# A change to a kernel

A Trainium2 kernel in raw Bass. Each change is traced through the code before it is run; then its result is given, and at the end why.

## The inputs

From the reference program:

~~~python
D_MODEL = 2048
BATCH = 1
SEQ = 256
DEPTH = 1
N_MEM = 256
D_MIX = 2 * D_MODEL
D_SSD = D_MIX // 2
D_SC = D_MIX - D_SSD
SSD_HEADDIM = 64
SSD_HEADS = D_SSD // SSD_HEADDIM
SSD_GROUPS = 4
SSD_STATE = 128
SSD_CONV = 4
SSD_CHUNK = 256
D_XBC = D_SSD + 2 * SSD_GROUPS * SSD_STATE
DT_MIN = 1e-3
DT_MAX = 1e-1
SC_CONV = 3
SC_GROUPS = 16
XA_HEADS = 4
XA_HEADDIM = 128
D_XA = XA_HEADS * XA_HEADDIM
D_FF = ((8 * D_MODEL + 3 * 256 - 1) // (3 * 256)) * 256
NORM_EPS = 1e-5
D_IN_PROJ = D_SSD + D_XBC + SSD_HEADS + 3 * D_SC
IN_SPLITS = [D_SSD,
             D_SSD + D_XBC,
             D_SSD + D_XBC + SSD_HEADS,
             D_SSD + D_XBC + SSD_HEADS + D_SC,
             D_SSD + D_XBC + SSD_HEADS + 2 * D_SC]
D_MIX_2 = D_MODEL
D_POOL = D_MIX_2 // 4
D_HYENA = 3 * D_MIX_2 // 8
D_GMLP = D_MIX_2 - D_POOL - D_HYENA
POOL_WINDOWS = (2, 4, 8, 16)
N_POOL_GROUPS = len(POOL_WINDOWS)
POOL_GROUP_DIM = D_POOL // N_POOL_GROUPS
HYENA_GROUP_DIM = 128
CHUNK = 128
def setup_inputs(seed=0):
    out = dict(first_inputs(seed))
    for name, value in second_inputs(seed + 1).items():
        if name != "x":
            out[name + "_2"] = value
    return out
def setup_inputs(seed=0):
    import zlib
    import numpy as np
    out = dict(_drawn_inputs(seed))
    spreads = {}
    factors = {'ssd_conv_b': 3.171,
     'd_skip': 6.956,
     'ssd_norm': 4.543,
     'sc_norm': 4.616,
     'mem_norm': 8.0,
     'norm_xa': 8.0,
     'norm_ffn': 4.46,
     'pool_b_2': 6.734,
     'hy_short_b_2': 8.0,
     'hy_filt_freq1_2': 8.0,
     'hy_filt_freq2_2': 23.059,
     'gm_ln_g_2': 3.082,
     'gm_ln_b_2': 8.0,
     'ffn_conv_b_2': 5.179,
     'norm_ffn_2': 3.046}
    for name, (base, spread) in spreads.items():
        noise = np.random.default_rng([zlib.crc32(name.encode()), seed]).standard_normal(out[name].shape)
        drawn = base * np.exp(spread * noise) if base else spread * noise
        out[name] = __import__('jax').numpy.asarray(drawn.astype(out[name].dtype))
    for name, factor in factors.items():
        out[name] = (out[name] * factor).astype(out[name].dtype)
    return out
~~~

## The kernel

This version passes the check below. Parts that the changes do not touch are left out, as marked.

~~~python
import concourse.bass as bass
from concourse import mybir
F32 = mybir.dt.float32
F32R = mybir.dt.float32r
ALU = mybir.AluOpType
ACT = mybir.ActivationFunctionType
AX = mybir.AxisListType
D = 2048
FT = 44
UN = 1024
NRAW = 4
NW = 4
AHEAD = 3
SC = 128.0 ** -0.5
PARAMS = [
    ("norm_mix", 16), ("conv_w", 96), ("conv_b", 24), ("ssd_norm", 16), ("d_skip", 16),
    ("sc_w", 48), ("sc_norm", 16), ("mem_norm", 16), ("norm_xa", 16), ("norm_ffn", 16),
    ("norm_final", 16), ("norm_mix_2", 16), ("pool_b", 4), ("pool_scale", 4), ("hy_w", 54),
    ("hy_b", 18), ("hy_skip", 6), ("norm_ffn_2", 16), ("fc_w", 264), ("fc_b", 88),
    ("dt_bias", 1), ("a_log", 1), ("f_b1", 1), ("f_fr1", 1), ("f_b2", 1),
    ("f_fr2", 1), ("rcnt", 64),
]
POFF = {}
# ... lines 24 to 27 left out
NPAR = _o
MAP = {}
# ... lines 30 to 35 left out
NWORDS = _o
class Col:
    def __init__(self, n, kind, i, src, c, groups, X, w, kn, ph, pair):
        self.n, self.kind, self.i, self.src, self.c = n, kind, i, src, c
        self.groups, self.X, self.w, self.kn, self.ph = groups, X, w, kn, ph
        self.pair = n % 2 if pair is None else pair
        self.before = None
class Waits:
    def __init__(self, e):
        self.e, self.passed = e, {}
    def wait_ge(self, sem, n):
        if self.passed.get(id(sem), 0) < n:
            self.e.wait_ge(sem, n)
            self.passed[id(sem)] = n
EVAC = ("k", "u", "c", "b", "bc", "xs", "z", "q", "gate", "up", "hv", "hx1", "hx0", "pool", "gu")
CONV = {"c": 3, "bc": 4, "xs": 4, "hv": 3, "hx1": 3, "hx0": 3, "gate2": 3, "up2": 3}
def columns():
    cols, units = [], []
    def add(kind, i, src, c, groups, X, ph, w=256, kn=4, pair=None, run=True):
        col = Col(len(cols), kind, i, src, c, list(groups), X, w, kn, ph, pair)
        col.before = ([None] + [d for d in cols if d.pair == col.pair])[-1]
        cols.append(col)
        if run:
            units.extend((col, g) for g in col.groups)
        return col
# ... lines 61 to 120 left out
    def turned(kind, chunk, wd, ph):
        for c in range(4):
            add(kind, c, wd, c, [k // 2 for k in chunk[::2]], "F1", ph, w=512, kn=2, pair=c if c > 1 else None)
# ... lines 124 to 139 left out
COLS, UNITS = columns()
NU = len(UNITS)
def of(kind):
    return [c for c in COLS if c.kind == kind]
def convs(col):
    return CONV.get(col.kind + "2" if col.kind in ("gate", "up") and col.ph == 4 else col.kind, 0)
# ... lines 146 to 173 left out
EVN, CVN, RTN, RDN, PREV = tables()
U_OSC = [[c for c in COLS if c.src == "w_osc"][7].last, [c for c in COLS if c.src == "w_osc"][-1].last]
U_OSSD = [c for c in COLS if c.src == "w_ossd"][-1].last
U_X1 = [max(c.last for c in COLS if c.X == "1" and c.ph == ph) for ph in range(5)]
U_O = [c for c in COLS if c.src == "w_o"][-1].last
U_O0 = [c for c in COLS if c.src == "w_o"][0].first
U_DOWN = [[c for c in COLS if c.src == w] for w in ("w_down", "w_down_2")]
U_OUT2 = [c for c in COLS if c.src == "w_out_2"][-1].last
SSD0 = {}
def slot_reader(f, kt):
    if kt < 16:
        return U_O if f == 0 else U_OUT2
    return [c for c in U_DOWN[f] if c.groups[0] * c.kn <= kt - 16 < (c.groups[-1] + 1) * c.kn][-1].last
def schedule():
    at = {}
    def put(s, piece, i):
        at.setdefault(s, []).append((piece, i))
# ... lines 191 to 209 left out
    def root(step, ni, d=(0, 1, 1, 2)):
        put(step, "nfin", ni)
        put(step + d[0], "nroot", ni)
        put(step + d[1], "nfinb", ni)
        put(step + d[2], "nbc", ni)
        put(step + d[3], "ntr", ni)
        put(step + d[3] + 1, "nrs", ni)
    root(10, 0)
    for st in range(2):
# ... lines 219 to 227 left out
    for c in COLS:
# ... lines 229 to 358 left out
        if c.kind == "gate" and c.i == 0:
            s = U_O + 1
            put(s, "fload", 0)
            put(s + 6, "fw3", 0)
            put(s + 5, "fz1m", 0)
            put(s + 9, "fz1", 0)
            put(s + 12, "fz2m", 0)
            put(s + 13, "fz2", 0)
            put(s + 14, "fzs", 0)
            for n in range(6):
                put(s + 16 + 3 * (n // 3), "fhm", n)
                put(s + 17 + 3 * (n // 3) + n % 3 // 2, "fh", n)
            for st in range(2):
                put(s + 22 + st, "fsum", st)
            for n in range(8):
                put(s + 26 + 3 * (n // 4), "fkm", n)
                put(s + 27 + 3 * (n // 4) + n % 4 // 2, "fk", n)
        if c.kind in ("hv", "hx1", "hx0"):
            put(es + 1, "conv", c)
        if c.kind == "hv" and c.i == 0:
            put(c.first, "bload", 0)
        if c.kind == "hx1":
            put(e + 3, "zmul", c)
        if c.kind == "hx1" and c.i == 2:
            for n in range(4):
                put(e + 2 + 2 * (n // 2), "ztm", n)
                put(e + 3 + 2 * (n // 2), "zt", n)
            for n, d in enumerate((4, 4, 6, 6, 6, 6, 8, 8)):
                put(e + d, "zfm", n)
                put(e + d + (2 if n == 5 else 1), "zf", n)
            for n, d in enumerate((9, 11, 14, 16)):
                put(e + d, "zk", n)
            for hf, d in ((0, 13), (1, 18)):
                put(e + d, "zc", hf)
                for i in range(3):
                    put(e + d + 2, "zim", 3 * hf + i)
                    put(e + d + 3 + i // 2, "zi", 3 * hf + i)
        if c.kind == "gv":
            put(e + 1, "vgelu", c)
        if c.kind == "gv" and c.i == 1:
            b = e + 8
            for st in range(2):
                put(b + 2 * st, "ln0", st)
# ... lines 402 to 422 left out
ONE = [(k, 0, m) for k in range(8) for m in range(2)]
EVEN = [(k, i, m) for k in range(4) for i in range(2) for m in range(2)]
HEAD = ([(k, i, m) for m in range(2) for k in range(2) for i in range(2)] + [(2, i, m) for m in range(2) for i in range(2)] +
        EVEN[12:])
TWOS = [(k, i, m) for k in range(4) for m in range(2) for i in range(2)]
OTHER = {"nmm", "nmm2", "ntr", "ntr2", "snt", "bmm", "dt5", "cbm", "ssd0", "ssd3", "sn0", "fz1m", "fz2m", "fhm", "fkm", "ztm", "zfm", "zim",
# ... lines 429 to 442 left out
PLAN = schedule()
STEPS = sorted(PLAN)
ORDER = unit_orders()
XCH = ((0, 2), (2, 4), (4, 8), (8, 12), (12, 16))
def halves(u):
    return 4 * u + 4 if u < 2 else u + 7
def program(nc, T_):
    guards = []
    def sem(name):
        g = nc.semaphore(name)
        guards.append(g)
        return g.__enter__()
    BASE = (nc.sbuf_base + 31) // 32 * 32
    slab = nc.sbuf_tensor("slab", [128, NWORDS + 8], F32)
    slab.__enter__()
    def at(name, words, dt=F32, base=None):
        return nc.alloc_sbuf_tensor_at(name, [128, words], dt, offset=4 * MAP[base or name] + BASE)
    hT = at("hT", 4096)
    X1 = at("X1", 8192, F32R)
    XG = at("XG", 8192, F32R)
# ... lines 463 to 472 left out
    RS = at("RS", 512)
    A = at("A", 13824)
    XM = at("XM", 13824, F32R, base="A")
    pguards = [nc.psum_tensor(f"ps{i}", [128, 512], F32) for i in range(8)]
    banks = [g.__enter__() for g in pguards]
# ... lines 478 to 480 left out
    d_par0, d_par, d_ident, d_mask, d_f1, d_f2, d_b2 = (sem("d_" + n) for n in ("par0", "par", "ident", "mask", "f1", "f2", "b2"))
# ... lines 482 to 487 left out
        "bsh", "bsl", "yh", "yl", "oh", "ol", "ph", "pl", "poh", "pol", "hoh", "hol", "guh", "gul"))
    sq, acc, fold, nmm, nsq, nv = (sem(n) for n in ("sq", "acc", "fold", "nmm", "nsq", "nv"))
    sq2, acc2, fold2, nmm2, fA, fv, hA, hP = (sem(n) for n in ("sq2", "acc2", "fold2", "nmm2", "fA", "fv", "hA", "hP"))
    s_ones, s_pad, s_gg, vc = (sem(n) for n in ("ones", "pad", "gg", "vc"))
    d_tok, tsq, nbc, ntr, nrs = [sem(f"d_tok{i}") for i in range(2)], sem("tsq"), sem("nbc"), sem("ntr"), sem("nrs")
    snb, snt, snc = (sem(n) for n in ("snb", "snt", "snc"))
    cG, bG, bsq, bsqV, gn, brA, br = (sem(n) for n in ("cG", "bG", "bsq", "bsqV", "gn", "brA", "br"))
    dtA, dtV, dtP, xbc, cb, cbv, zs = (sem(n) for n in ("dtA", "dtV", "dtP", "xbc", "cb", "cbv", "zs"))
    d_acs, d_bb = sem("d_acs"), [sem(f"d_bb{i}") for i in range(3)]
    sT, sx, sR, sE, sMg, sMv, sY, s4, s5, sS, s6 = (sem(n) for n in (
        "sT", "sx", "sR", "sE", "sMg", "sMv", "sY", "s4", "s5", "sS", "s6"))
    snm, snA, snv, yv = (sem(n) for n in ("snm", "snA", "snv", "yv"))
    qk, sm, dv, ex, pt, ptc, pv = (sem(n) for n in ("qk", "sm", "dv", "ex", "pt", "ptc", "pv"))
    gs, pr = sem("gs"), sem("pr")
    fP, fV, fl, fsA, fsV = sem("fP"), sem("fV"), sem("fl"), sem("fsA"), sem("fsV")
    zm, zP, zA, zfP, zfA, zfV, zkV, zkG, ziP, ziV, hoV = (sem(n) for n in (
        "zm", "zP", "zA", "zfP", "zfA", "zfV", "zkV", "zkG", "ziP", "ziV", "hoV"))
    vg_s, lnV, lnA, lnG, gP, gV, ug, um = (sem(n) for n in ("vg", "lnV", "lnA", "lnG", "gP", "gV", "ug", "um"))
    pV, pP, p2V = (sem(n) for n in ("pV", "pP", "p2V"))
    htP, htA, og, outA, outV = (sem(n) for n in ("htP", "htA", "og", "outA", "outV"))
    def P(name, i=0, p=128):
        return par[0:p, POFF[name] + i:POFF[name] + i + 1]
    def a_(off, n, p=128):
        return A[0:p, off:off + n]
    def tile(i, n=1):
        return Tt[:, 256 * i:256 * (i + n)]
    def EVb(c, i=0, n=1):
        return tile(2 * (c.n % 2) + i, n)
    def Sb(c, i=0, n=1):
        return tile(4 + 2 * (c.n % 2) + i, n)
    def Rb(c, i):
        k = 2 * (c.n % 2) + i
        return Rt[:, 264 * k:264 * k + 264]
    def hp(q, st):
        return hT[:, 1024 * q + 512 * st:1024 * q + 512 * st + 512]
    def ocol(a, st, n=1):
        return vT[:, 160 + a + st:160 + a + st + n]
    gfin = lambda q: a_(4096 + 512 * q, 512)
    def bank(c, i):
        return banks[2 * c.pair + i]
    def dx(k):
        return d_x[[k < b for a, b in XCH].index(True)]
    def hk(k, n=1):
        return hT[:, k * 256:(k + n) * 256]
    def Xhi(X, k):
        return X[:, k * 512:k * 512 + 256]
    def Xlo(X, k):
        return X[:, k * 512 + 256:k * 512 + 512]
    def rsb(ni):
        i = (ni + 1) % 2
        return RS[:, 256 * i:256 * i + 256]
    memT = a_(8192, 4096)
    tok = lambda st: a_(4096 + 2048 * st, 2048)
    MORD = (0, 1, 2, 3, 12, 13, 14, 15, 4, 5, 6, 7, 8, 9, 10, 11)
# ... lines 542 to 547 left out
    XS = lambda j: a_(2048 + 256 * (j % 8), 256)
    ZS = lambda j: a_(4096 + 256 * (j % 8), 256)
    BT = lambda g: a_(6144 + 256 * g, 256)
    CT = lambda g: a_(7168 + 256 * g, 256)
# ... lines 552 to 559 left out
    bb = lambda q: a_(6400 + 512 * q, 512)
    acs_dram = nc.dram_tensor("acs_rows", (16, 512), F32).ap()
    sacc = lambda g: tile(8 + g % 2)
    srs = lambda g: Rt[:, 264 * (4 + g % 2) + 3:264 * (4 + g % 2) + 259]
    vT = tile(12)
    qT = lambda hd: Gf[:, 3072 + 256 * hd:3328 + 256 * hd]
    Pp = lambda hd: Gf[:, 4096 + 512 * hd:4608 + 512 * hd]
    PT = lambda hd: Gf[:, 6144 + 512 * hd:6656 + 512 * hd]
    st_ = lambda hd, st, i: a_(13312 + 16 * hd + 8 * st + i, 1)
    KS = a_(0, 3072).rearrange("p (m c) -> p m c", m=4)
    Fm, IF = a_(3072, 512), a_(3584, 512)
    dec, w3, hf = a_(5888, 1536), a_(7424, 1536), a_(8960, 3072)
    feat, w1, w2 = a_(12032, 256, 33), a_(12288, 64, 33), a_(12352, 128, 64)
    fz, fk_, fz2 = a_(12480, 256, 64), a_(12736, 256), a_(12992, 256)
    w3h, w3l, fzs = XM[:, 4096:5632], XM[:, 7424:8960], XM[:, 13248:13504]
    zT = lambda e_: a_(5888 + 256 * e_, 256)
    x0 = lambda e_: a_(7424 + 256 * e_, 256)
    vg = lambda e_: a_(8960 + 256 * e_, 256)
    ws, bs, wp = a_(10496, 768), a_(11264, 768), a_(12032, 512)
    ce, cones = a_(12544, 280), a_(12832, 256)
    gain2, zt, vt = Gf[:, 0:1536], Gf[:, 2048:3584], Gf[:, 6656:8192]
    zf = [v.rearrange("p (m c) -> p m c", m=4) for v in (Gf[:, 5120:6656], a_(4096, 1536))]
    zd = lambda h2, q: zt[:, 768 * q + 384 * h2:768 * q + 384 * h2 + 384]
    zta, ztb, ztc = (Gf[:, 3584 + 384 * i:3584 + 384 * i + 384] for i in range(3))
    def norm_of(c):
        return 1 if c.kind == "k" else c.ph + 1 if c.ph else 0
    def ev_done(c):
        if c.kind == "r":
            return rP, RTN[c.n]
        if c.kind == "rn":
            return (acc2, c.i) if c.i < 7 else (nmm2, 1)
        return evD, EVN[c.n]
    def s_done(c):
        n = 2 * c.i + 2
        if c.kind == "rn":
            return (acc, 7 * c.ph + c.i) if c.i < 7 else (nmm, c.ph + 1)
        return {"c": (cG, n), "b": (bG, n), "bc": (xbc, n), "xs": (xbc, n + 8), "gate": (pr, n), "up": (pl, n),
                "hx1": (zm, n), "pool": (pV, 7 * n), "gu": (gul, n)}[c.kind]
# ... lines 598 to 611 left out
    def ev_out(c, i):
        if c.kind == "k":
            return kT(2 * c.i + i)
        if c.kind == "u":
            return Uo[i]
        if c.kind == "z":
            return ZS(2 * c.i + i)
        if c.kind == "q":
            return qT(2 * c.i + i)
        if c.kind != "c" and convs(c):
            return Rb(c, i)[:, 3:259]
        return Sb(c, i)
    def conv_out(c, i):
        if c.kind == "c":
            return Co[i]
        if c.kind == "hv":
            return zT(2 * c.i + i)
        if c.kind == "hx0":
            return x0(2 * c.i + i)
        return Sb(c, i)
    def conv_of(c, i):
        n = 2 * c.i + i
        return {"c": (1, "sc_w", 16, n, None), "bc": (0, "conv_w", 24, 16 + n, "conv_b"), "xs": (0, "conv_w", 24, n, "conv_b"),
                "hv": (2, "hy_w", 18, 12 + n, "hy_b"), "hx1": (2, "hy_w", 18, 6 + n, "hy_b"), "hx0": (2, "hy_w", 18, n, "hy_b"),
                "gate": (2, "fc_w", 88, n - 44, "fc_b"), "up": (2, "fc_w", 88, n, "fc_b")}[c.kind]
    def col_of(ni, a, n=2):
        return vT[:, 64 + 8 * ni + a:64 + 8 * ni + a + n]
    def col2(a):
        return vT[:, 112 + a:114 + a]
    def cols_sn(g, a):
        return vT[:, 120 + 8 * g + a:122 + 8 * g + a]
    def sbank(g):
        return banks[7 if g == 3 else 6]
    def sn_at(g, n):
        if g < 2:
            return 5 * g + n
        return 9 + g if n == 1 else 11 + 4 * (g - 2) + n
    def nbank(ni):
        return banks[4 if ni in (2, 4, 5) else 6]
    def spread(ni):
        return tile(8 if ni == 0 else 10 if ni == 1 else 9)
    def norm_gain(ph, k):
        if ph == 3:
            return gg[:, k:k + 1]
        return P({1: "norm_xa", 2: "norm_ffn", 4: "norm_ffn_2"}[ph], k)
    def sq_of(ni, p, c):
        if p == 0:
            return tile(8, 2)
        return Sb(c, 0, 2) if c else tile(4 + 2 * (p % 2), 2)
    def no(ni):
        return ni - (ni > 1)
    RN = {c.ph + 1: [d for d in COLS if d.kind == "rn" and d.ph == c.ph] for c in of("rn")}
    MEAN = 1.0 / D
    EPS = [1e-5, 1e-5, 1e-5, 1e-5, 1e-5, 1e-6, 1e-6]
    def sync(e):
        w = Waits(e)
        def load(u):
            col, g = UNITS[u]
            r = u % NRAW
            if u >= NRAW:
                w.wait_ge(lo, halves(u - NRAW))
            e.dma_start(raw[:, r * UN:(r + 1) * UN], T_[col.src][col.c, g]).then_inc(d_raw[r], 16)
        def loadx(n):
            a, b = XCH[n]
            e.dma_start(hT[:, 256 * a:256 * b], T_["xT"][:, 256 * a:256 * b]).then_inc(d_x[n], 16)
        col, g = UNITS[0]
        for k in range(2):
            e.dma_start(raw[:, 512 * k:512 * k + 512], T_[col.src][col.c, g][:, 512 * k:512 * k + 512]).then_inc(d_part[k], 16)
            if k == 0:
                loadx(0)
# ... lines 682 to 685 left out
        for s in STEPS:
            for piece, i in PLAN[s]:
# ... lines 688 to 712 left out
                if piece == "fload":
# ... lines 714 to 717 left out
                    for dst, name in ((Fm, "dftF"), (dec, "decay")):
                        e.dma_start(dst, T_[name]).then_inc(d_f2, 16)
                if piece == "gload":
                    w.wait_ge(mm, U_OUT2 + 1)
                    e.dma_start(a_(4096, 2048), T_["gfin"].to_broadcast([128, 2048])).then_inc(d_b2, 16)
                if piece == "bload":
                    w.wait_ge(fl, 6)
                    w.wait_ge(fV, 35)
                    w.wait_ge(mm, U_DOWN[0][-1].last + 1)
                    for dst, name in ((IF, "dftI"), (ws, "gm_ws"), (bs, "gm_bs"), (wp, "pool_w"), (gain2, "gm_gb")):
                        e.dma_start(dst, T_[name]).then_inc(d_b2, 16)
        for st, waits, a, b in ((0, ((outA, 2),), 0, 2), (0, ((outV, 2),), 2, 4), (1, ((outV, 3),), 2, 3), (1, ((outA, 3),), 0, 1),
                                (1, ((outV, 4),), 3, 4)):
# ... lines 731 to 737 left out
    def tensor(e):
# ... lines 739 to 816 left out
        def values(i):
            w.wait_ge(ptc, i + 1)
            w.wait_ge(vc, 2 * (i // 2) + 2)
            for mt in range(2):
                t = e.matmul(banks[4 + i][:, 0:256], vv(mt)[:, 128 * i:128 * i + 128], PT(i)[:, 256 * mt:256 * mt + 256],
                             start=(mt == 0), stop=(mt == 1))
            t.then_inc(pv, 1)
        def turn(dst, src, n=128, p=128):
            return e.transpose(dst, src, ident[0:p, 0:p])
        for s in STEPS:
# ... lines 827 to 839 left out
            for piece, i in PLAN[s]:
# ... lines 841 to 885 left out
                if piece == "bmm":
# ... lines 887 to 890 left out
                    e.matmul(banks[4 + j % 2][:, :], onesr, gsh, start=True, stop=False)
                    e.matmul(banks[4 + j % 2][:, :], onesr, gsl, start=False, stop=True).then_inc(gn, 1)
                if piece == "dt5":
                    w.wait_ge(d_ident, 16)
# ... lines 895 to 900 left out
                if piece == "cbm":
# ... lines 902 to 906 left out
                    e.matmul(b[:, 0:256], BT(i)[:, 0:128], CT(i)[:, 0:256], start=True, stop=True)
                    e.matmul(b[:, 256:384], BT(i)[:, 128:256], CT(i)[:, 128:256], start=True, stop=True).then_inc(cb, 1)
                if piece == "ssd0":
                    tb = banks[4 + i % 2]
# ... lines 911 to 962 left out
                if piece == "fz1m":
                    w.wait_ge(d_f1, 80)
                    w.wait_ge(nrs, 3)
                    e.matmul(banks[4][0:64, 0:256], w1, feat, start=True, stop=True).then_inc(fP, 1)
                if piece == "fz2m":
                    w.wait_ge(fl, 1)
                    e.matmul(banks[4][:, 0:256], w2, fz, start=True, stop=True).then_inc(fP, 1)
                if piece == "fhm":
                    st, c = i // 3, i % 3
                    w.wait_ge(fsV, 2)
                    if st:
                        w.wait_ge(fV, (15, 17, 18)[c])
                    b = banks[4 + c]
                    e.matmul(b[:, :], fzs[:, 128 * st:128 * st + 128], w3h[:, 512 * c:512 * c + 512], start=True, stop=False)
                    e.matmul(b[:, :], fzs[:, 128 * st:128 * st + 128], w3l[:, 512 * c:512 * c + 512], start=False,
                             stop=True).then_inc(fP, 1)
                if piece == "fkm":
                    c, m = i // 4, i % 4
                    w.wait_ge(fV, 27)
                    if c and m % 2:
                        w.wait_ge(fV, 28 + m)
                    elif c:
                        w.wait_ge(fl, 3 + m // 2)
                    src = (dec[:, 768 * (m % 2):768 * (m % 2) + 768], hf[:, 1536 * (m % 2):1536 * (m % 2) + 768])[m // 2]
                    e.matmul(banks[4 + m][:, 0:384], Fm[:, 128 * m:128 * m + 128], src[:, 384 * c:384 * c + 384],
                             start=True, stop=True).then_inc(fP, 1)
                if piece == "ztm":
                    c, st = i // 2, i % 2
                    w.wait_ge(zm, 3 * c + 3)
                    w.wait_ge(fA, 3)
                    w.wait_ge(fV, 35)
                    w.wait_ge(fl, 6)
                    for n in range(3):
                        t = turn(banks[4 + i][:, 128 * n:128 * n + 128], zT(3 * c + n)[:, st::2])
                    t.then_inc(zP, 1)
                if piece == "zfm":
                    h2, m = i // 4, i % 4
                    w.wait_ge(zA, 2 * h2 + 2)
                    if i < 4 and m > 1:
                        w.wait_ge(zA, 4)
                    elif i > 3 and m % 2:
                        w.wait_ge(zfV, m + 1)
                    elif i > 3:
                        w.wait_ge(zfA, m // 2 + 1)
                    e.matmul(banks[4 + m][:, 0:384], Fm[:, 128 * m:128 * m + 128],
                             zt[:, 768 * (m % 2) + 384 * h2:768 * (m % 2) + 384 * h2 + 384], start=True, stop=True).then_inc(zfP, 1)
                if piece == "zim":
                    h2, n = i // 3, i % 3
                    b = banks[4 + n // 2][:, 256 * (n % 2):256 * (n % 2) + 256]
                    w.wait_ge(zkV, 12 * h2 + 12)
                    w.wait_ge(d_b2, 80)
                    w.wait_ge(ziV, 3 * h2)
                    ch = slice(128 * n, 128 * n + 128)
                    for st, parts in ((0, (zf[h2][:, 0, ch], zd(h2, 1)[:, ch])), (1, (zd(h2, 0)[:, ch], zf[h2][:, 2, ch]))):
                        for q in range(2):
                            t = e.matmul(b[:, 128 * st:128 * st + 128], parts[q], IF[:, 256 * st + 128 * q:256 * st + 128 * q + 128],
                                         start=(q == 0), stop=(q == 1))
                    t.then_inc(ziP, 1)
                if piece == "gmm":
                    w.wait_ge(lnG, 2)
                    w.wait_ge(d_b2, 80)
                    w.wait_ge(zfV, 8)
                    w.wait_ge(zfA, 4)
                    if i > 1:
                        w.wait_ge(gV, i - 1)
# ... lines 1028 to 1031 left out
                if piece == "pool1":
                    w.wait_ge(pV, 7 * i + 7)
                    w.wait_ge(ziV, 6)
                    if i > 1:
                        w.wait_ge(p2V, i - 1)
                    e.matmul(banks[4 + i % 2][:, 0:256], wp[:, 128 * i:128 * i + 128], tile(8 + i), start=True, stop=True).then_inc(pP, 1)
    def scalar(e):
        w = Waits(e)
        def copy(out, in_, scale=1.0):
            return e.activation(out, in_, ACT.Copy, scale=scale)
# ... lines 1042 to 1046 left out
        for s in STEPS:
            for piece, i in PLAN[s]:
# ... lines 1049 to 1057 left out
                if piece == "mgain":
                    for k in MORD[i:i + 2]:
                        w.wait_ge(d_part[k // 4], 32 if k < 8 else 16)
                        if 4 <= k < 12:
                            w.wait_ge(yl, 16)
                        copy(Xhi(XM, k), memT[:, k * 256:(k + 1) * 256], P("mem_norm", k)).then_inc(mh, 1)
                if piece == "xgain":
                    w.wait_ge(d_par0, 16)
# ... lines 1066 to 1129 left out
                if piece == "nrs2":
                    w.wait_ge(nmm2, 2)
                    w.wait_ge(evS, EVN[[c for c in COLS if c.src == "w_up"][-1].n])
                    copy(rsb(3), banks[5][:, 256:512]).then_inc(fA, 1)
                if piece == "hscale":
# ... lines 1135 to 1144 left out
                if piece == "osq":
                    for st in range(2):
# ... lines 1147 to 1152 left out
                        if i.c:
                            w.wait_ge(sq, 39 + 2 * i.c + st)
                        e.activation(tile(8 + 2 * st, 2), src, ACT.Square, accum_out=ocol(2 * i.c, st)).then_inc(sq, 1)
                if piece == "opre":
                    w.wait_ge(s_ones, 1)
# ... lines 1158 to 1184 left out
                if piece == "conv":
                    for n in range(2):
# ... lines 1187 to 1196 left out
                        e.activation(conv_out(i, n), Rb(i, n)[:, off:off + 256], ACT.Identity, scale=P(wn, ch),
                                     bias=P(bn, ch) if bn else 0.0).then_inc(cvA, 1)
                if piece == "bsq":
                    j = i.i
# ... lines 1201 to 1214 left out
                if piece == "bsplit":
                    for n in range(2):
                        w.wait_ge(br, 6 * i.i + 5 + n)
                        copy(Xhi(XG, 2 * i.i + n), Vo[n]).then_inc(bsh, 1)
                if piece == "dt0":
                    w.wait_ge(mm, i.last + 1)
# ... lines 1221 to 1295 left out
                if piece == "sn2h":
                    g, n = i
                    w.wait_ge(mm, U_OSC[g // 2] + 1)
                    for k in (4 * g + 2 * n, 4 * g + 2 * n + 1):
                        w.wait_ge(yv, k + 1)
                        copy(Xhi(XG, k), XS(k)).then_inc(yh, 1)
                if piece == "att1":
                    for st in range(2):
# ... lines 1304 to 1309 left out
                if piece == "att6":
                    w.wait_ge(pv, i + 1)
                    w.wait_ge(mm, U_OSSD + 1)
                    copy(Xhi(XG, i), banks[4 + i][:, 0:256]).then_inc(oh, 1)
                if piece == "gsilu":
                    for n in range(2):
                        if convs(i):
                            w.wait_ge(cvV, CVN[i.n] - 1 + n)
                        else:
                            w.wait_ge(evS, EVN[i.n] - 1 + n)
                        e.activation(Sb(i, n), Sb(i, n), ACT.Silu).then_inc(gs, 1)
                if piece == "prodh":
                    for n in range(2):
                        kt = 2 * i.i + n
                        f, k = divmod(kt, FT)
                        w.wait_ge(pr, kt + 1)
                        w.wait_ge(mm, slot_reader(f, k) + 1)
                        copy(Xhi(XG, k % 16), Sb(i, n)).then_inc(ph, 1)
                if piece == "fw3":
                    w.wait_ge(d_f1, 80)
                    copy(w3h, w3).then_inc(fsA, 1)
                if piece == "fzs":
                    w.wait_ge(fl, 2)
                    copy(fzs, fz2).then_inc(fsA, 1)
                if piece == "fz1":
                    w.wait_ge(fV, 7)
                    e.activation(fz, fz, ACT.Sin).then_inc(fl, 1)
                if piece == "fz2":
                    w.wait_ge(fV, 14)
                    e.activation(fz2, fz2, ACT.Sin).then_inc(fl, 1)
                if piece == "fk" and i % 2 == 0:
                    c, m = i // 4, i % 4
                    w.wait_ge(fP, 9 + i)
                    copy(KS[:, 1 + m, 384 * c:384 * c + 384], banks[4 + m][:, 0:384]).then_inc(fl, 1)
                if piece == "zt":
                    c, st = i // 2, i % 2
                    w.wait_ge(zP, i + 1)
                    w.wait_ge(mm, U_DOWN[0][-1].last + 1)
                    copy(zt[:, 768 * st + 384 * c:768 * st + 384 * c + 384], banks[4 + i][:, 0:384]).then_inc(zA, 1)
                if piece == "zf" and i % 2 == 0:
                    h2, m = i // 4, i % 4
                    w.wait_ge(zfP, i + 1)
                    copy(zf[h2][:, 1 + m, :], banks[4 + m][:, 0:384]).then_inc(zfA, 1)
                if piece == "houth":
                    w.wait_ge(ziP, 6)
                    for n in range(2):
                        w.wait_ge(hoV, 2 * i + n + 1)
                        copy(Xhi(XG, 4 + 2 * i + n), x0(2 * i + n)).then_inc(hoh, 1)
                if piece == "vgelu":
                    w.wait_ge(mm, i.last + 1)
                    w.wait_ge(fv, 8)
                    for st in range(2):
                        o = 768 * st + 512 * i.i
                        e.activation(vt[:, o:o + i.w], bank(i, st)[:, 0:i.w], ACT.Gelu_apprx_tanh,
# ... lines 1364 to 1371 left out
                if piece == "umulh":
                    w.wait_ge(ziP, 6)
                    w.wait_ge(gP, 6)
                    for n in range(2):
                        w.wait_ge(um, 2 * i.i + n + 1)
                        copy(Xhi(XG, 10 + 2 * i.i + n), Sb(i, n)).then_inc(guh, 1)
                if piece == "pool2":
                    w.wait_ge(p2V, i + 1)
                    w.wait_ge(lnG, 2)
                    copy(Xhi(XG, i), tile(8 + i)).then_inc(poh, 1)
    def vector(e):
        w = Waits(e)
        def tt(out, a, b, op):
            return e.tensor_tensor(out, a, b, op)
        def ts(out, a, s1, s2, op0, op1=None):
            return e.tensor_scalar(out, a, s1, s2, op0, op1) if op1 is not None else e.tensor_scalar(out, a, s1, s2, op0)
        def stt(out, a, s1, b, op0, op1):
            return e.scalar_tensor_tensor(out, a, s1, b, op0, op1)
        for s in STEPS:
            for piece, i in PLAN[s]:
                if piece == "split0":
                    q = slice(256 * i, 256 * i + 256)
                    w.wait_ge(hi, i + 1)
                    tt(wl[:, q], raw[:, q], wh[:, q].bitcast(F32), ALU.subtract).then_inc(lo, 1)
                if piece == "split":
                    r, b = i % NRAW, i % NW
                    w.wait_ge(hi, halves(i))
                    tt(wl[:, b * UN:(b + 1) * UN], raw[:, r * UN:(r + 1) * UN], wh[:, b * UN:(b + 1) * UN].bitcast(F32),
                       ALU.subtract).then_inc(lo, 1)
                if piece == "mgainl":
                    for k in MORD[i:i + 2]:
                        w.wait_ge(mh, MORD.index(k) + 1)
                        stt(Xlo(XM, k), memT[:, k * 256:(k + 1) * 256], P("mem_norm", k), Xhi(XM, k).bitcast(F32),
                            ALU.mult, ALU.subtract).then_inc(ml, 1)
                if piece == "xgain":
                    w.wait_ge(x1h, i + 1)
                    stt(Xlo(X1, i), hk(i), P("norm_mix", i), Xhi(X1, i).bitcast(F32), ALU.mult, ALU.subtract).then_inc(x1l, 1)
                if piece == "gain":
                    for n in range(2):
                        k = 2 * i.i + n
                        w.wait_ge(x1h, 16 * i.ph + k + 1)
                        stt(Xlo(X1, k), hk(k), norm_gain(i.ph, k), Xhi(X1, k).bitcast(F32), ALU.mult, ALU.subtract).then_inc(x1l, 1)
                if piece == "nsq" and i[1] == 7 and i[0] < 6:
                    ni = i[0]
# ... lines 1416 to 1562 left out
                if piece == "bsql":
                    w.wait_ge(bsq, 2 * i.i + 2)
                    tt(gsl, gsq, gsh.bitcast(F32), ALU.subtract).then_inc(bsqV, 1)
                if piece == "brs":
                    j = i.i
# ... lines 1568 to 1581 left out
                if piece == "bsplit":
                    for n in range(2):
                        k = 2 * i.i + n
                        w.wait_ge(bsh, k + 1)
                        tt(Xlo(XG, k), Vo[n], Xhi(XG, k).bitcast(F32), ALU.subtract).then_inc(bsl, 1)
                if piece == "dt0":
                    x = dtb[0]
# ... lines 1589 to 1598 left out
                if piece == "dt3":
# ... lines 1600 to 1602 left out
                    w.wait_ge(dtV, 5)
                    tt(b4, b1, b4, ALU.subtract).then_inc(dtV, 1)
                    e.reciprocal(b6, b2).then_inc(dtV, 1)
                    w.wait_ge(dtV, 7)
# ... lines 1607 to 1668 left out
                if piece == "sn2l":
                    g, n = i
                    for k in (4 * g + 2 * n, 4 * g + 2 * n + 1):
                        w.wait_ge(yh, k + 1)
                        tt(Xlo(XG, k), XS(k), Xhi(XG, k).bitcast(F32), ALU.subtract).then_inc(yl, 1)
                if piece == "att1":
                    w.wait_ge(qk, i + 1)
# ... lines 1676 to 1687 left out
                if piece == "att6":
                    w.wait_ge(oh, i + 1)
                    tt(Xlo(XG, i), banks[4 + i][:, 0:256], Xhi(XG, i).bitcast(F32), ALU.subtract).then_inc(ol, 1)
                if piece == "prod":
                    c = i
# ... lines 1693 to 1701 left out
                if piece == "prodl":
                    c = i
                    for n in range(2):
                        kt = 2 * c.i + n
                        k = kt % FT
                        w.wait_ge(ph, kt + 1)
                        tt(Xlo(XG, k % 16), Sb(c, n), Xhi(XG, k % 16).bitcast(F32), ALU.subtract).then_inc(pl, 1)
                if piece in ("fz1", "fz2"):
                    z, t0, n = (fz, 0, 64) if piece == "fz1" else (fz2, 7, 128)
                    k = fk_[0:n, :]
                    b, f = ("f_b1", "f_fr1") if piece == "fz1" else ("f_b2", "f_fr2")
                    w.wait_ge(fP, 1 + t0 // 7)
                    ts(z, banks[4][0:n, 0:256], P(b, p=n), P(f, p=n), ALU.add, ALU.mult).then_inc(fV, 1)
                    w.wait_ge(fV, t0 + 1)
                    ts(k, z, 0.15915494309189535, 12582912.0, ALU.mult, ALU.add).then_inc(fV, 1)
                    w.wait_ge(fV, t0 + 2)
                    ts(k, k, -12582912.0, None, ALU.add).then_inc(fV, 1)
                    for m, c in enumerate((6.28125, 0.0019350051879882812, 3.0199159819e-07)):
                        w.wait_ge(fV, t0 + 3 + m)
                        stt(z, k, -c, z, ALU.mult, ALU.add).then_inc(fV, 1)
                    w.wait_ge(fV, t0 + 6)
                    ts(z, z, 3.1415925, -3.1415925, ALU.min, ALU.max).then_inc(fV, 1)
                if piece == "fw3":
                    w.wait_ge(fsA, 1)
                    tt(w3l, w3, w3h.bitcast(F32), ALU.subtract).then_inc(fsV, 1)
                if piece == "fzs":
                    w.wait_ge(fsA, 2)
                    lo_ = fzs[64:128, :]
                    tt(lo_, fz2[64:128, :], lo_.bitcast(F32), ALU.subtract).then_inc(fsV, 1)
                if piece == "fh":
                    st, c = i // 3, i % 3
                    w.wait_ge(fP, 3 + i)
                    w.wait_ge(d_f2, 32)
                    for a, n, d in (((0, 512, 0),), ((0, 256, 512), (256, 256, 0)), ((0, 512, 256),))[c]:
                        o = 1536 * st + 512 * c + a
                        tt(hf[:, o:o + n], banks[4 + c][:, a:a + n], dec[:, 768 * st + d:768 * st + d + n], ALU.mult).then_inc(fV, 1)
                if piece == "fsum":
                    if i == 0:
                        w.wait_ge(fV, 22)
                        e.memset(hf[0:1, 768:1536], 0.0).then_inc(fV, 1)
                    fw, bw = hf[:, 1536 * i:1536 * i + 768], hf[:, 1536 * i + 768:1536 * i + 1536]
                    w.wait_ge(fV, 23)
                    tt(dec[:, 768 * i:768 * i + 768], fw, bw, ALU.add).then_inc(fV, 1)
                    w.wait_ge(fV, 24 + 2 * i)
                    tt(fw, fw, bw, ALU.subtract).then_inc(fV, 1)
                if piece == "fk" and i % 2:
                    c, m = i // 4, i % 4
                    k0, k1 = (KS[:, q, 384 * c:384 * c + 384] for q in (m - 1, m))
                    b = banks[4 + m][:, 0:384]
                    w.wait_ge(fP, 9 + i)
                    w.wait_ge(fl, 3 + i // 2)
                    tt(k0, k1, b, ALU.add).then_inc(fV, 1)
                    if m == 1:
                        tt(k1, k1, b, ALU.subtract).then_inc(fV, 1)
                    else:
                        tt(k1, b, k1, ALU.subtract).then_inc(fV, 1)
                if piece == "bload":
                    w.wait_ge(fV, 35)
                    w.wait_ge(fl, 6)
                    e.memset(cones, 1.0).then_inc(s_gg, 1)
                if piece == "zmul":
                    for n in range(2):
                        k = 2 * i.i + n
                        w.wait_ge(cvV, CVN[i.n] - 1 + n)
                        tt(zT(k), zT(k), Sb(i, n), ALU.mult).then_inc(zm, 1)
                if piece == "zf" and i % 2:
                    h2, m = i // 4, i % 4
                    z0, z1 = zf[h2][:, m - 1, :], zf[h2][:, m, :]
                    b = banks[4 + m][:, 0:384]
                    w.wait_ge(zfP, i + 1)
                    w.wait_ge(zfA, i // 2 + 1)
                    tt(z0, z1, b, ALU.add).then_inc(zfV, 1)
                    if m == 1:
                        tt(z1, z1, b, ALU.subtract).then_inc(zfV, 1)
                    else:
                        tt(z1, b, z1, ALU.subtract).then_inc(zfV, 1)
                if piece == "zk":
                    h2, m = i // 2, i % 2
                    sl, t0 = slice(384 * h2, 384 * h2 + 384), 12 * h2 + 4 * m
                    zr, zi, kr, ki = zf[h2][:, m, :], zf[h2][:, 2 + m, :], KS[:, m, sl], KS[:, 2 + m, sl]
                    w.wait_ge(zfV, 4 * h2 + 4)
                    w.wait_ge(zkV, t0)
                    tt(zta, zr, kr, ALU.mult).then_inc(zkV, 1)
                    tt(ztc, zr, ki, ALU.mult).then_inc(zkV, 1)
                    w.wait_ge(zkG, 2 * i + 1)
                    w.wait_ge(zkV, t0 + 2)
                    tt(zr, zta, ztb, ALU.subtract).then_inc(zkV, 1)
                    w.wait_ge(zkG, 2 * i + 2)
                    tt(zi, zi, ztc, ALU.add).then_inc(zkV, 1)
                if piece == "zc":
                    z = zf[i]
                    w.wait_ge(zkV, 12 * i + 8)
                    tt(zd(i, 0), z[:, 0, :], z[:, 1, :], ALU.subtract).then_inc(zkV, 1)
                    tt(z[:, 0, :], z[:, 0, :], z[:, 1, :], ALU.add).then_inc(zkV, 1)
                    tt(zd(i, 1), z[:, 2, :], z[:, 3, :], ALU.subtract).then_inc(zkV, 1)
                    tt(z[:, 2, :], z[:, 2, :], z[:, 3, :], ALU.add).then_inc(zkV, 1)
                if piece == "zi":
                    n = i % 3
                    o = zT(i).rearrange("p (s q) -> p s q", q=2)
                    y = banks[4 + n // 2][:, 256 * (n % 2):256 * (n % 2) + 256].rearrange("p (q s) -> p s q", q=2)
                    w.wait_ge(ziP, 3 * (i // 3) + 3)
                    w.wait_ge(zm, i + 1)
                    stt(o, o, P("hy_skip", i), y, ALU.mult, ALU.add).then_inc(ziV, 1)
                if piece == "hout":
                    w.wait_ge(cvV, CVN[of("hx0")[i].n])
                    for n in range(2):
                        k = 2 * i + n
                        w.wait_ge(ziV, k + 1)
                        tt(x0(k), x0(k), zT(k), ALU.mult).then_inc(hoV, 1)
                if piece == "houth":
                    for n in range(2):
                        k = 2 * i + n
                        w.wait_ge(hoh, k + 1)
                        tt(Xlo(XG, 4 + k), x0(k), Xhi(XG, 4 + k).bitcast(F32), ALU.subtract).then_inc(hol, 1)
                if piece == "ln0":
                    v = vt[:, 768 * i:768 * i + 768]
# ... lines 1818 to 1826 left out
                if piece == "ln1":
# ... lines 1828 to 1838 left out
                    w.wait_ge(d_b2, 80)
                    stt(v, v, q(12, 1), gain2[:, 0:768], ALU.subtract, ALU.mult).then_inc(lnV, 1)
                    w.wait_ge(lnV, 5 * i + 13)
                    stt(v, v, q(16, 1), gain2[:, 768:1536], ALU.mult, ALU.add).then_inc(lnG, 1)
# ... lines 1843 to 1854 left out
                if piece == "umulh":
                    for n in range(2):
                        k = 2 * i.i + n
                        w.wait_ge(guh, k + 1)
                        tt(Xlo(XG, 10 + k), Sb(i, n), Xhi(XG, 10 + k).bitcast(F32), ALU.subtract).then_inc(gul, 1)
                if piece == "pool0":
                    g, t0 = i, 7 * i
# ... lines 1862 to 1871 left out
                    w.wait_ge(pV, t0 + 3)
                    tt(d, ce[:, 8 + half:264 + half], ce[:, 8 - half:264 - half], ALU.subtract).then_inc(pV, 1)
                    w.wait_ge(pV, t0 + 4)
                    o = POFF["rcnt"] + 16 * g
                    tt(d[:, 0:8], d[:, 0:8], par[:, o:o + 8], ALU.mult).then_inc(pV, 1)
                    tt(d[:, 248:256], d[:, 248:256], par[:, o + 8:o + 16], ALU.mult).then_inc(pV, 1)
                    w.wait_ge(pV, t0 + 6)
                    stt(d, d, 1.0 / (2 * half), s_, ALU.mult, ALU.subtract).then_inc(pV, 1)
                if piece == "pool2":
                    w.wait_ge(pP, i + 1)
                    ts(tile(8 + i), banks[4 + i % 2][:, 0:256], P("pool_b", i), P("pool_scale", i), ALU.add, ALU.mult).then_inc(p2V, 1)
                    w.wait_ge(poh, i + 1)
                    tt(Xlo(XG, i), tile(8 + i), Xhi(XG, i).bitcast(F32), ALU.subtract).then_inc(pol, 1)
                if piece == "ores":
                    c = i
# ... lines 1887 to 1925 left out
    def gpsimd(e):
# ... lines 1927 to 1929 left out
        def add(out, a, b, op=ALU.add):
            return e.tensor_tensor(out, a, b, op)
        for s in STEPS:
            for piece, i in PLAN[s]:
# ... lines 1934 to 1992 left out
                if piece == "zk":
                    h2, m = i // 2, i % 2
                    sl = slice(384 * h2, 384 * h2 + 384)
                    zi, kr, ki = zf[h2][:, 2 + m, :], KS[:, m, sl], KS[:, 2 + m, sl]
                    w.wait_ge(zfV, 4 * h2 + 4)
                    w.wait_ge(zkV, 12 * h2 + 4 * m)
                    add(ztb, zi, ki, ALU.mult).then_inc(zkG, 1)
# ... lines 2000 to 2012 left out
def kernel(**inputs):
# ... lines 2014 to 2018 left out
    I = {k: np.asarray(v) for k, v in inputs.items()}
    def pack(w, n=256, k=4):
        r, c = w.shape
        return np.ascontiguousarray(w.reshape(r // (128 * k), k, 128, c // n, n).transpose(3, 0, 2, 1, 4)).reshape(
            c // n, r // (128 * k), 128, k * n)
    def cols(v):
        return v.reshape(-1, 128).T
    def taps(w):
        return w.reshape(-1, 128).T
    def pad(v):
        o = np.zeros((128, 1), f)
        o[:v.shape[0], 0] = v
        return o
# ... lines 2032 to 2050 left out
    def fm(x):
        return np.ascontiguousarray(x.T.reshape(-1, 128, 256).transpose(1, 0, 2)).reshape(128, -1)
# ... lines 2053 to 2062 left out
    P = {
# ... lines 2064 to 2072 left out
        "f_b2": pad(np.tile(I["hy_filt_b2_2"][0], 2)), "f_fr2": pad(np.tile(I["hy_filt_freq2_2"][0], 2)),
# ... lines 2074 to 2082 left out
    E, O = ang[0:128], ang[128:256]
    def rows(m, k):
        return np.ascontiguousarray(m.astype(f).reshape(k, 128, -1).transpose(1, 0, 2)).reshape(128, -1)
    arr["dftF"] = np.concatenate([np.cos(E), np.cos(O), np.sin(E), np.sin(O)], axis=1).astype(f)
    arr["dftI"] = (np.concatenate([np.cos(E).T, np.sin(E).T, np.cos(O).T, np.sin(O).T], axis=1) / 256).astype(f)
    tt = np.linspace(0.0, 1.0, 256, dtype=f)[:, None]
# ... lines 2089 to 2094 left out
    arr["f_w2"] = np.tile(arr["f_w2"], (1, 2))
# ... lines 2096 to 2101 left out
    T_ = {k: nc.dram_tensor(f"in_{k}", v.shape, mybir.dt.from_np(v.dtype), kind="ExternalInput").ap() for k, v in arr.items()}
    T_["out"] = nc.dram_tensor("out_0", (128, 4096), F32, kind="ExternalOutput").ap()
# ... lines 2104 to 2108 left out
~~~

## The check

Each version is built for the chip and then run in the instruction-level simulator with its race detector on. The run must end, and the outputs must be finite and agree with the reference within bounds. A version can fail by a data race, a semaphore race, a deadlock, NaN or inf, wrong values, a read of memory that it has not written, or a refusal by the build. The simulator fills memory that was never written with NaN and refuses most reads of bytes that still belong to an earlier tile.

## Change 1, to the kernel above

~~~diff
--- before.py
+++ after.py
@@ -371,8 +371,13 @@
             for st in range(2):
                 put(s + 22 + st, "fsum", st)
             for n in range(8):
-                put(s + 26 + 3 * (n // 4), "fkm", n)
-                put(s + 27 + 3 * (n // 4) + n % 4 // 2, "fk", n)
+                put(s + 33 + 3 * (n // 4), "fkm", n)
+                put(s + 34 + 3 * (n // 4) + n % 4 // 2, "fk", n)
+            put(s + 15, "fmh", 0)
+            put(s + 16, "fml", 0)
+            for n in range(4):
+                put(s + 24 + 2 * n, "fsh", n)
+                put(s + 25 + 2 * n, "fsl", n)
         if c.kind in ("hv", "hx1", "hx0"):
             put(es + 1, "conv", c)
         if c.kind == "hv" and c.i == 0:
@@ -383,6 +388,7 @@
             for n in range(4):
                 put(e + 2 + 2 * (n // 2), "ztm", n)
                 put(e + 3 + 2 * (n // 2), "zt", n)
+                put(e + 3 + 2 * (n // 2), "ztl", n)
             for n, d in enumerate((4, 4, 6, 6, 6, 6, 8, 8)):
                 put(e + d, "zfm", n)
                 put(e + d + (2 if n == 5 else 1), "zf", n)
@@ -500,8 +506,8 @@
     qk, sm, dv, ex, pt, ptc, pv = (sem(n) for n in ("qk", "sm", "dv", "ex", "pt", "ptc", "pv"))
     gs, pr = sem("gs"), sem("pr")
     fP, fV, fl, fsA, fsV = sem("fP"), sem("fV"), sem("fl"), sem("fsA"), sem("fsV")
-    zm, zP, zA, zfP, zfA, zfV, zkV, zkG, ziP, ziV, hoV = (sem(n) for n in (
-        "zm", "zP", "zA", "zfP", "zfA", "zfV", "zkV", "zkG", "ziP", "ziV", "hoV"))
+    zm, zP, zA, zV, zfP, zfA, zfV, zkV, zkG, ziP, ziV, hoV = (sem(n) for n in (
+        "zm", "zP", "zA", "zV", "zfP", "zfA", "zfV", "zkV", "zkG", "ziP", "ziV", "hoV"))
     vg_s, lnV, lnA, lnG, gP, gV, ug, um = (sem(n) for n in ("vg", "lnV", "lnA", "lnG", "gP", "gV", "ug", "um"))
     pV, pP, p2V = (sem(n) for n in ("pV", "pP", "p2V"))
     htP, htA, og, outA, outV = (sem(n) for n in ("htP", "htA", "og", "outA", "outV"))
@@ -572,6 +578,13 @@
     feat, w1, w2 = a_(12032, 256, 33), a_(12288, 64, 33), a_(12352, 128, 64)
     fz, fk_, fz2 = a_(12480, 256, 64), a_(12736, 256), a_(12992, 256)
     w3h, w3l, fzs = XM[:, 4096:5632], XM[:, 7424:8960], XM[:, 13248:13504]
+    Fh = lambda m: XM[:, (5632, 13504)[m // 2] + 128 * (m % 2):(5632, 13504)[m // 2] + 128 * (m % 2) + 128]
+    Fl = lambda m: XM[:, 3072 + 128 * m:3200 + 128 * m]
+    FSM = (0, 2, 1, 3)
+    fs_at = lambda m: (5888 if m < 2 else 8960) + (768 if m < 2 else 1536) * (m % 2)
+    fsh = lambda m: XM[:, (4096, 4864, 7424, 8192)[m]:(4096, 4864, 7424, 8192)[m] + 768]
+    fsl = lambda m: XM[:, fs_at(m):fs_at(m) + 768]
+    zth, ztl = XM[:, 8960:10496], XG[:, 2048:3584]
     zT = lambda e_: a_(5888 + 256 * e_, 256)
     x0 = lambda e_: a_(7424 + 256 * e_, 256)
     vg = lambda e_: a_(8960 + 256 * e_, 256)
@@ -978,14 +991,15 @@
                              stop=True).then_inc(fP, 1)
                 if piece == "fkm":
                     c, m = i // 4, i % 4
-                    w.wait_ge(fV, 27)
+                    w.wait_ge(fsV, 7)
                     if c and m % 2:
                         w.wait_ge(fV, 28 + m)
                     elif c:
                         w.wait_ge(fl, 3 + m // 2)
-                    src = (dec[:, 768 * (m % 2):768 * (m % 2) + 768], hf[:, 1536 * (m % 2):1536 * (m % 2) + 768])[m // 2]
-                    e.matmul(banks[4 + m][:, 0:384], Fm[:, 128 * m:128 * m + 128], src[:, 384 * c:384 * c + 384],
-                             start=True, stop=True).then_inc(fP, 1)
+                    b, ch = banks[4 + m][:, 0:384], slice(384 * c, 384 * c + 384)
+                    e.matmul(b, Fh(m), fsh(m)[:, ch], start=True, stop=False)
+                    e.matmul(b, Fh(m), fsl(m)[:, ch], start=False, stop=False)
+                    e.matmul(b, Fl(m), fsh(m)[:, ch], start=False, stop=True).then_inc(fP, 1)
                 if piece == "ztm":
                     c, st = i // 2, i % 2
                     w.wait_ge(zm, 3 * c + 3)
@@ -997,15 +1011,17 @@
                     t.then_inc(zP, 1)
                 if piece == "zfm":
                     h2, m = i // 4, i % 4
-                    w.wait_ge(zA, 2 * h2 + 2)
+                    w.wait_ge(zV, 2 * h2 + 2)
                     if i < 4 and m > 1:
-                        w.wait_ge(zA, 4)
+                        w.wait_ge(zV, 4)
                     elif i > 3 and m % 2:
                         w.wait_ge(zfV, m + 1)
                     elif i > 3:
                         w.wait_ge(zfA, m // 2 + 1)
-                    e.matmul(banks[4 + m][:, 0:384], Fm[:, 128 * m:128 * m + 128],
-                             zt[:, 768 * (m % 2) + 384 * h2:768 * (m % 2) + 384 * h2 + 384], start=True, stop=True).then_inc(zfP, 1)
+                    b, ch = banks[4 + m][:, 0:384], slice(768 * (m % 2) + 384 * h2, 768 * (m % 2) + 384 * h2 + 384)
+                    e.matmul(b, Fh(m), zth[:, ch], start=True, stop=False)
+                    e.matmul(b, Fh(m), ztl[:, ch], start=False, stop=False)
+                    e.matmul(b, Fl(m), zth[:, ch], start=False, stop=True).then_inc(zfP, 1)
                 if piece == "zim":
                     h2, n = i // 3, i % 3
                     b = banks[4 + n // 2][:, 256 * (n % 2):256 * (n % 2) + 256]
@@ -1328,6 +1344,15 @@
                 if piece == "fw3":
                     w.wait_ge(d_f1, 80)
                     copy(w3h, w3).then_inc(fsA, 1)
+                if piece == "fmh":
+                    w.wait_ge(d_f2, 32)
+                    copy(XM[:, 5632:5888], Fm[:, 0:256]).then_inc(fsA, 1)
+                    copy(XM[:, 13504:13760], Fm[:, 256:512]).then_inc(fsA, 1)
+                if piece == "fsh":
+                    m = FSM[i]
+                    w.wait_ge(fP, 8)
+                    w.wait_ge(fV, 24 + i)
+                    copy(fsh(m), a_(fs_at(m), 768)).then_inc(fsA, 1)
                 if piece == "fzs":
                     w.wait_ge(fl, 2)
                     copy(fzs, fz2).then_inc(fsA, 1)
@@ -1345,7 +1370,7 @@
                     c, st = i // 2, i % 2
                     w.wait_ge(zP, i + 1)
                     w.wait_ge(mm, U_DOWN[0][-1].last + 1)
-                    copy(zt[:, 768 * st + 384 * c:768 * st + 384 * c + 384], banks[4 + i][:, 0:384]).then_inc(zA, 1)
+                    copy(zth[:, 768 * st + 384 * c:768 * st + 384 * c + 384], banks[4 + i][:, 0:384]).then_inc(zA, 1)
                 if piece == "zf" and i % 2 == 0:
                     h2, m = i // 4, i % 4
                     w.wait_ge(zfP, i + 1)
@@ -1728,6 +1753,17 @@
                     w.wait_ge(fsA, 2)
                     lo_ = fzs[64:128, :]
                     tt(lo_, fz2[64:128, :], lo_.bitcast(F32), ALU.subtract).then_inc(fsV, 1)
+                if piece == "fml":
+                    for m in (0, 2):
+                        w.wait_ge(fsA, 3 + m // 2)
+                        o = 3072 + 128 * m
+                        h_ = (5632, 13504)[m // 2]
+                        t = tt(XM[:, o:o + 256], a_(o, 256), XM[:, h_:h_ + 256].bitcast(F32), ALU.subtract)
+                    t.then_inc(fsV, 1)
+                if piece == "fsl":
+                    m = FSM[i]
+                    w.wait_ge(fsA, 5 + i)
+                    tt(fsl(m), a_(fs_at(m), 768), fsh(m).bitcast(F32), ALU.subtract).then_inc(fsV, 1)
                 if piece == "fh":
                     st, c = i // 3, i % 3
                     w.wait_ge(fP, 3 + i)
@@ -1764,6 +1800,10 @@
                         k = 2 * i.i + n
                         w.wait_ge(cvV, CVN[i.n] - 1 + n)
                         tt(zT(k), zT(k), Sb(i, n), ALU.mult).then_inc(zm, 1)
+                if piece == "ztl":
+                    o = 768 * (i % 2) + 384 * (i // 2)
+                    w.wait_ge(zA, i + 1)
+                    tt(ztl[:, o:o + 384], banks[4 + i][:, 0:384], zth[:, o:o + 384].bitcast(F32), ALU.subtract).then_inc(zV, 1)
                 if piece == "zf" and i % 2:
                     h2, m = i // 4, i % 4
                     z0, z1 = zf[h2][:, m - 1, :], zf[h2][:, m, :]
~~~

### Trace

1. The diff in order.
   - Schedule: `fkm`/`fk` move 7 steps later. `fmh` is at s+15, `fml` at s+16, `fsh` at s+24+2n and `fsl` at s+25+2n. `ztl` is added beside `zt`.
   - Semaphore: `zV`.
   - Views: `Fh`, `Fl`, `fsh`, `fsl` and `zth` on `XM`; `ztl` on `XG`.
   - Tensor: `fkm` and `zfm` become three F32R matmuls per bank, gated by `fsV` 7 and `zV`.
   - Scalar: `fmh` and `fsh` added; `zt` now writes `zth`.
   - Vector: `fml`, `fsl`, `ztl` added.

2. Word map of A in the filter phase.
   - `KS` 0-3072, `Fm` 3072-3584, `IF` 3584-4096, `w3h` 4096-5632.
   - `dec` 5888-7424, `w3`/`w3l` 7424-8960, `hf` 8960-12032.
   - `feat`, `w1`, `w2`, `fz`, `fk_`, `fz2` run to 13248, and `fzs` is 13248-13504.
   - `Fh` takes 5632-5888 and 13504-13760. Both are gaps among the printed filter views, and A ends at 13824.
   - `Fl(m)` lies exactly over `Fm`. Space does not grow.

3. Are the `fsA` counts right? Scalar order is `fw3` 1, `fzs` 2, `fmh` 3 and 4, `fsh` 5 to 8. `fml` waits 3 for m=0 and 4 for m=2; `fsl` waits 5+i, so 5, 6, 7, 8. They match.

4. Are the `fsV` counts right? Vector gives `fw3` 1, `fzs` 2, `fml` 3 (only its second op increments), `fsl` 4 to 7. `fhm` still waits 2 and `fkm` waits 7. The first `fml` op has no increment, but the Trainium skill (the TensorE page) calls the VectorE queue strict FIFO. Its writes at 3072-3328 are not touched by the second op, and the first reader, `fkm`, comes after four more Vector ops that each waited on Scalar.

5. Does `fml` read loaded and rounded data? `fmh` waits `d_f2` 32, which is both DMAs (`dftF`, `decay`). Vector inherits that through `fsA` 3. m=0 subtracts 5632-5888 from 3072-3328; m=2 subtracts 13504-13760 from 3328-3584. `Fl(2)`=3328 pairs with `Fh(2)`=13504 and `Fl(3)`=3456 with `Fh(3)`=13632. The indices agree.

6. Does `fsh` read finished sums? `fz1` and `fz2` give 14 on `fV`, and `fh` gives 4 per st, so 22. Then memset 23, `fsum` 0 gives `dec` 24 and `fw` 25, and `fsum` 1 gives 26 and 27.
   - i=0, m=0: address 5888, wait 24.
   - i=1, m=2: address 8960, wait 25.
   - i=2, m=1: address 6656, wait 26.
   - i=3, m=3: address 10496, wait 27.

   Each wait names the producer of those words, and the addresses equal the old `src` slices.

7. Does `fsh` overwrite weights in use? Its targets 4096, 4864, 7424 and 8192 lie over `w3h` and `w3l`, read by `fhm`. `fP` is 1 and 2 from `fz1m`/`fz2m`, then 3 to 8 from six `fhm`. `w.wait_ge(fP, 8)` closes it.

8. `fsl` is in place over its source. Source and output coincide exactly. The raw sum was made on Vector itself, and the needed wait comes through Scalar: `fsA` 5+i follows `fV` 24+i. Scalar's read is also finished by then.

9. `fkm` bank reuse: `fV` 27 is no longer waited directly, but `fsV` 7 follows `fsA` 8, which follows `fV` 27, so `fh` has left banks 4-6. For c=1 the old waits stay: `fV` 29 and 31 for m=1 and 3, `fl` 3 and 4 for m=0 and 2. Each m uses its own bank; start is set on the first matmul, stop and the `fP` increment on the third. `fP` 9+i in `fk` still fits. All operands are F32R views written as F32R.

10. Can the later placement hang? `fhm` ends at s+19, `fh` at s+21, `fsum` at s+23, `fsl` 3 at s+31, `fkm` at s+33 to s+36 and `fk` through s+38. Every dependency points to an earlier step. `D_FF`=5632 gives 22 gate and 22 up columns of four units, well over 38 steps before `hv`.

11. The `z` phase, `zth` at 8960-10496. It covers `fsl(2)`, whose last readers are `fkm`. `ztm` waits `fV` 35 and `fl` 6, so every `fk` and thus every `fkm` is complete before `zP` and `zt`. `ws` is loaded at 10496, the exclusive end of `zth`, also after `fl` 6 and `fV` 35.

12. `vg(0..5)` occupies the same 8960-10496. Could it be written while `zfm` reads `zth`? Its writer is left out. `gmm` waits `zfV` 8 and `zfA` 4, meaning all eight `zfm` were evacuated; a writer taking `gmm` results is therefore later. The printed lines show no earlier writer.

13. `ztl` at `XG[2048:3584]`. The definition of `Gf` is left out, but `zt` waits for the last down unit before a `Gf` write and `bload` does so for `gain2`, which fits `Gf` sharing words with `XG`. Under that reading `ztl` takes the old `zt` words. `ztl` waits `zA`, after Scalar waited for the down units. `zc` 0 writes `zd(0,·)`, columns 0-384 and 768-1152, only after `zkV` 8 and hence `zfV` 4; `zfm` 0-3 are done, and `zfm` 4-7 use the other halves. `zc` 1 likewise follows `zfV` 8.

14. `zV` run: `ztl` n reads bank 4+n and raises `zV` to n+1. `zfm` 0 and 1 write banks 4 and 5 after `zV` 2; `zfm` 2 and 3 write 6 and 7 after `zV` 4; `zfm` 4-7 wait `zV` 4. `zA` n+1 precedes `ztl` n, so Scalar and Vector do not read one bank together. Steps: `ztm` 0,1 e+2, `zt`/`ztl` e+3, `zfm` 0,1 e+4, `zt`/`ztl` 2,3 e+5, `zfm` 2-5 e+6. No cycle.

15. Does anything destroy `Fh` or `Fl` before `zfm`? `zf[1]` is 4096-5632, `zT` starts at 5888, `IF` at 3584, and `cones` ends at 13088. `gload` covers 5632 only after `U_OUT2`. `x0` now overlies `fsh(2)` and `fsh(3)`; those results come from units Tensor runs after `fkm`, and the Trainium skill says matmuls complete in program order. Hidden small tiles near 13504 cannot be checked.

16. Values: hi·hi + hi·lo + lo·hi drops only lo·lo, in both transforms. The channel slices of `zth` and `ztl`, 768·(m%2)+384·h2, equal those written.

17. The counts, addresses and bank hand-offs close. The riskiest new access is `zth` over the `fsl`/`vg` words, closed by `fV` 35 with `fl` 6 before it and `gmm`'s `zfV` 8 after it. The remaining doubt is hidden tenants of 13504-13760 and of `vg`. The forecast is a pass.

Verdict before the run: it passes the check (chance of passing: 83 in 100).

### Result

The version passed the check.

## Why change 1 passed

A near version read memory that it had not written, or went out of bounds:

~~~text
RuntimeError: Attempt to read data for sbuf tensor A_63 (id: 21) accessed memory that's potentially conflicting with
  - XM_64 (line 465, 
~~~

From that version to this one:

~~~diff
--- before.py
+++ after.py
@@ -1759,5 +1759,5 @@
                         o = 3072 + 128 * m
                         h_ = (5632, 13504)[m // 2]
-                        t = tt(XM[:, o:o + 256], a_(o, 256), a_(h_, 256), ALU.subtract)
+                        t = tt(XM[:, o:o + 256], a_(o, 256), XM[:, h_:h_ + 256].bitcast(F32), ALU.subtract)
                     t.then_inc(fsV, 1)
                 if piece == "fsl":
~~~

The easiest place to break is the high part of the DFT matrix. `fmh` writes it only through the F32R view: `copy(XM[:, 5632:5888], Fm[:, 0:256])` and the copy to `XM[:, 13504:13760]`. `A` and `XM` are two tensors over the same slab words, and in the simulator most reads must use the name that last wrote those bytes. `fml` does so with `XM[:, h_:h_ + 256].bitcast(F32)`, while its other operand, `a_(o, 256)`, reads `Fm`, which was loaded by DMA through `A`.

The near version read `a_(h_, 256)` instead: same bytes, same order, wrong name. Its message says a read of `A_63` met memory conflicting with `XM_64`. The message is cut off and names no instruction, but this operand is the only difference, so the cause is well pinned. The rule comes from the check's statement and the message, not from a skill page. Whether that read would harm a chip is not run.

The other new reads keep the rule. `fsh` reads `a_(fs_at(m), 768)`, written through `dec` and `hf`. `fsl` reads that before its own `XM` write and takes `fsh(m)` through `XM`. Ordering holds by `w.wait_ge(fsA, 3 + m // 2)`, `fsA, 5 + i`, `fV, 24 + i`, `fP, 8` and `fsV, 7`.

The trace in hindsight. The forecast was right. Steps 3 to 9 decided it by counts and addresses. Step 5 checked the addresses of the `fml` operands but not the view each is read through, which is what the near version got wrong; step 9 spoke of views only for the matmul operands.

Step 10 is false in "Every dependency points to an earlier step": `fk` 0 and `fk` 1 both sit at s+34, and Vector's `fk` 1 waits `fl` 3, which Scalar's `fk` 0 raises. It is harmless, since Scalar's `fk` 0 waits only `fP` 9.

Steps 12, 13 and 15 rested partly on left-out lines: the writer of `vg`, the definition of `Gf`, and possible tenants near 13504. The pass settles them for the simulator only.

To carry over. When a change splits values into parts kept in a second-dtype view over the same words, check for each new read that it uses the view that last wrote those bytes, besides checking address and wait.
